# A change to a kernel

A Trainium2 kernel in raw Bass. Each change is traced through the code before it is run; then its result is given, and at the end why.

## The inputs

From the reference program:

~~~python
D_MODEL = 1024
BATCH = 1
SEQ = 256
DEPTH = 1
CHUNK = 64
P_DIM = 256
SB_HEAD_DIM = 64
SB_WIDTH = 3 * D_MODEL // 8
SB_HEADS = SB_WIDTH // SB_HEAD_DIM
SB_QBLOCK = 128
ML_HEADS = 4
ML_WIDTH = 3 * D_MODEL // 8
ML_HEAD_DIM = ML_WIDTH // ML_HEADS
CONV_K = 4
SGU_WIDTH = D_MODEL - SB_WIDTH - ML_WIDTH
SGU_GROUPS = 4
SGU_GROUP_DIM = SGU_WIDTH // SGU_GROUPS
SGU_BLOCK = 128
IN_SPLITS = (SB_WIDTH, SB_WIDTH, SB_WIDTH, ML_WIDTH, ML_WIDTH, ML_WIDTH, ML_WIDTH, ML_HEADS, ML_HEADS, SGU_WIDTH, SGU_WIDTH)
N_IN = 3 * SB_WIDTH + 4 * ML_WIDTH + 2 * ML_HEADS + 2 * SGU_WIDTH
N_GROUPS = 4
EXPERTS_PER_GROUP = 8
N_EXPERTS = N_GROUPS * EXPERTS_PER_GROUP
TOP_K = 2
D_EXPERT = D_MODEL // 4
MOE_BLOCK = 512
EPS = 1e-6
F32 = jnp.float32
CONV_WIDTH = D_MODEL
CONV_TAPS = 31
DIFF_HEADS = 8
DIFF_HEAD_DIM = 64
DIFF_V_DIM = 2 * DIFF_HEAD_DIM
QK_WIDTH = DIFF_HEADS * 2 * DIFF_HEAD_DIM
ATTN_WIDTH = DIFF_HEADS * DIFF_V_DIM
ROPE_THETA = 500000.0
Q_BLOCK = 128
TOP_K_2 = 8
def setup_inputs(seed=0):
    out = dict(first_inputs(seed))
    for name, value in second_inputs(seed + 1).items():
        if name != "x":
            out[name + "_2"] = value
    return out
def setup_inputs(seed=0):
    import zlib
    import numpy as np
    out = dict(_drawn_inputs(seed))
    spreads = {}
    factors = {'conv_b': 3.664,
     'igate_b': 46.644,
     'sgu_ln_b': 3.869,
     'router_gb': 3.415,
     'router_eb': 2.961,
     'ple_norm_g': 2.904,
     'norm1_g_2': 2.667,
     'conv_dw_b_2': 4.176,
     'conv_ln_g_2': 3.118,
     'conv_ln_b_2': 7.364,
     'b_pw2_2': 5.397,
     'q_norm_g_2': 4.268,
     'k_norm_g_2': 5.502,
     'lambda_q1_2': 124.96,
     'lambda_k1_2': 124.312,
     'lambda_q2_2': 7.469,
     'lambda_k2_2': 4.346,
     'subln_g_2': 2.757}
    for name, (base, spread) in spreads.items():
        noise = np.random.default_rng([zlib.crc32(name.encode()), seed]).standard_normal(out[name].shape)
        drawn = base * np.exp(spread * noise) if base else spread * noise
        out[name] = __import__('jax').numpy.asarray(drawn.astype(out[name].dtype))
    for name, factor in factors.items():
        out[name] = (out[name] * factor).astype(out[name].dtype)
    return out
~~~

## The kernel

This version passes the check below. Parts that the changes do not touch are left out, as marked.

~~~python
import contextlib
import math
import numpy as np
import concourse.bass as bass
from concourse import mybir
F32 = mybir.dt.float32
I32 = mybir.dt.int32
BF16 = mybir.dt.bfloat16
F32R = mybir.dt.float32r
ALU = mybir.AluOpType
ACT = mybir.ActivationFunctionType
AX = mybir.AxisListType
P = 128
T = 256
TT = T // P
D = 1024
KC = D // P
# ... lines 18 to 35 left out
PER = 4
# ... lines 37 to 39 left out
ACC, BG, BT, BD = 0, 4, 5, 6
ROUND_INT = float(2 ** 23)
LOG_EXP = "natural_log_exp_and_others"
# ... lines 43 to 59 left out
def wait_if(eng, sem, value):
    if not isinstance(value, int) or value > 0:
        eng.wait_ge(sem, value)
# ... lines 63 to 69 left out
def moe_sp_first(sp, m, ev, first, last):
    for s in range(first, last):
        slot = m.gu_slot(s)
        if m.before[slot]:
            sp.wait_ge(ev(m.before[slot][0]), m.before[slot][1])
        m.load_gu(sp, slot, fixed_expert(m, place(s)), ev(f"w_in{slot}"))
# ... lines 76 to 78 left out
def moe_sp(sp, m, ev):
# ... lines 80 to 121 left out
        both = [sp.value_load(m.lst[0:1, bass.ds(g + (2 + j) * JOBS, 1)], min_val=0, max_val=m.E - 1) for j in range(2)]
# ... lines 123 to 129 left out
    with sp.If(n > m.FIXED):
        pair(m.FIXED, m.begin[m.NQ - 1])
        with sp.Fori(0, (m.most - m.FIXED) // 8) as c:
            with sp.If(n > c * 8 + m.FIXED + 1):
                with sp.Fori(0, 8) as k:
# ... lines 135 to 157 stand in the diff
    loose = dict(allow_small_or_imprecise_dtypes=True)
    at = m.rank_at.rearrange("p (i j) -> p i j", j=PER)
    pool.iota(at[:, :, 0:2], pattern=[[2, NQ], [1, 2]], base=PINNED // 2, channel_multiplier=0, **loose)
# ... lines 161 to 197 left out
def moe_act(act, m, ev, ps):
    def rows_out(at, r):
        act.wait_ge(ev(m.p + "T"), at)
        act.copy(m.xsT[:, 4 * r:4 * r + 4, :].rearrange("p a b -> p (a b)"), ps[:, BT, :]).then_inc(ev(m.p + "Te"), 1)
    rows_out(1, 0)
    rows_out(2, 1)
# ... lines 204 to 210 stand in the diff
        act.wait_ge(ev(m.p + "down"), g * 2 + 1)
        act.activation(m.ys[:, 0:512], ps[:, BD, :], ACT.Copy, scale=m.sc[:, 1:2]).then_inc(ev(m.p + "ya"), 1)
    rounds(act, m, ev, one)
def moe_dve(dve, m, ev, ps, shared=None):
    E = m.E
    def columns(experts, firsts):
        for j in range(PER):
            dve.tensor_tensor(m.oneh[:, :, JOB * j:JOB * j + JOB], firsts[j // 2].unsqueeze(1).to_broadcast([P, TT, JOB]),
                              m.pos[:, :, experts[j]].to_broadcast([P, TT, JOB]), ALU.is_equal)
            dve.tensor_copy(m.tgs[:, :, 1 + j:2 + j], m.gate[:, :, experts[j]])
        dve.drain()
        dve.tensor_copy(m.oneb, m.oneh)
        dve.drain().then_inc(ev(m.p + "oneh"), 1)
# ... lines 224 to 231 left out
        which = [fixed_expert(m, PER * i + j) for j in range(PER)]
        columns([slice(e, e + 1) for e in which], [m.iota[:, chunk:chunk + JOB]] * 2)
    def slot_columns():
# ... lines 235 to 248 stand in the diff
    dve.tensor_copy(m.order, ps[:, BD, 0:E])
    dve.drain()
    dve.tensor_copy(m.lst[0:1, m.L_X:m.L_X + E], m.order[0:1, :])
# ... lines 252 to 255 left out
    job_lists(dve, m, ev)
    dve.wait_ge(ev(m.p + "jobrows"), 1)
    dve.tensor_copy(m.lst[0:1, 0:4 * JOBS], ps[0:1, BD + 1, 0:4 * JOBS])
# ... lines 259 to 265 stand in the diff
        dve.drain().then_inc(ev(m.p + "hTe"), 1)
        wait_if(dve, ev(m.p + "comb"), g)
        dve.tensor_scalar(m.S, m.iota[:, T:2 * T], m.sc[:, 0:1], None, ALU.is_equal).then_inc(ev(m.p + "S"), 1)
# ... lines 269 to 271 left out
        dve.tensor_scalar(m.ys[:, 512:1024], ps[:, BD + 1, :], m.sc[:, 1:2], None, ALU.mult)
# ... lines 273 to 275 left out
        dve.tensor_copy(m.sc, m.scn)
        dve.drain()
        dve.tensor_tensor(m.low, m.ys, m.high.bitcast(F32), ALU.subtract)
        dve.drain().then_inc(ev(m.p + "split"), 1)
    rounds(dve, m, ev, one)
# ... lines 281 to 287 stand in the diff
        for c in range(4):
            f = slice((4 * r + c) * P, (4 * r + c + 1) * P)
            for part in range(3):
# ... lines 291 to 303 left out
    pe.wait_ge(ev(m.p + "oneh"), 1)
# ... lines 305 to 313 left out
    def one(g, gu, down, gu_here=(), down_here=()):
# ... lines 315 to 331 left out
        pe.wait_ge(ev(m.p + "oneh"), g + 2)
        pick(0)
        if not isinstance(g, int) or g > 0:
            pe.wait_ge(ev(m.p + "S"), g)
            pe.wait_ge(ev(m.p + "split"), g)
            combine()
        pe.wait_ge(ev(m.p + "hid"), g + 1)
# ... lines 339 to 341 left out
        last.then_inc(ev(m.p + "hT"), 1)
# ... lines 343 to 375 left out
    pe.wait_ge(ev(m.p + "split"), total)
# ... lines 377 to 388 left out
        last = pe.matmul(ps[0:E, BT, 0:1], m.mask[:, t, :], m.ones[:, 0:1], start=(t == 0), stop=(t == TT - 1))
# ... lines 390 to 412 left out
def job_lists(dve, m, ev):
# ... lines 414 to 431 left out
    dve.tensor_tensor_reduce(out=m.junk, in0=m.past, in1=m.end, scale=1.0, scalar=0.0, op0=ALU.mult, op1=ALU.max,
                             accum_out=start)
# ... lines 434 to 438 left out
    dve.tensor_tensor_reduce(out=m.junk, in0=m.begun, in1=m.lim, scale=1.0, scalar=0.0, op0=ALU.mult, op1=ALU.add,
                             accum_out=lim)
    dve.drain()
    dve.tensor_tensor_reduce(out=m.junk, in0=m.begun, in1=m.base, scale=1.0, scalar=0.0, op0=ALU.mult, op1=ALU.add,
                             accum_out=base)
# ... lines 444 to 467 left out
def build_program(nc, A, out):
    ctx = contextlib.ExitStack()
    with ctx:
        def sb(name, shape, dt=F32):
            return ctx.enter_context(nc.sbuf_tensor(name, shape, dt))
        sems = {}
        def ev(name):
            if name not in sems:
                sems[name] = nc.alloc_semaphore(name=name)
            return sems[name]
# ... lines 478 to 483 left out
        x_tm = sb("x_tm", [P, TT, D])
        WORK = 16032
        big = sb("big", [P, TT * D + KC * T + WORK])
        hn_tm = big[:, 0:TT * D].rearrange("p (t d) -> p t d", t=TT)
        hT = big[:, TT * D:TT * D + KC * T].rearrange("p (k t) -> p k t", k=KC)
        work = big[:, TT * D + KC * T:]
        dring = big[:, 0:DOWN_SLOTS * 2 * D].rearrange("p (s x) -> p s x", s=DOWN_SLOTS)
        DOWNS = DOWN_SLOTS * 2 * D - TT * D - KC * T
        pcol = sb("pcol", [P, 1])
        group = sb("group", [P, PER])
        ident = sb("ident", [P, P])
# ... lines 495 to 504 left out
        stat = sb("stat", [P, 64])
        eps_c = sb("eps_c", [P, 1])
        EPSC = eps_c[:, 0:1]
        parts = sb("parts", [P, TT, D], F32R)
# ... lines 509 to 516 left out
        ps = ctx.enter_context(nc.psum_tensor("ps", [P, 8, 512], F32))
        def carver(at=0):
            at = [at]
            def take(name, shape):
                n = 1
                for d in shape[1:]:
                    n *= d
                v = work[0:shape[0], at[0]:at[0] + n]
                at[0] += n
                assert at[0] <= WORK, (name, at[0])
                if len(shape) == 3:
                    v = v.rearrange("p (a b) -> p a b", a=shape[1])
                if len(shape) == 4:
                    v = v.rearrange("p (a b c) -> p a b c", a=shape[1], b=shape[2])
                return v
# ... lines 532 to 555 left out
        def moe_buffers(prefix, E, group_rounds, beyond):
            m = Moe()
            take = carver(DOWNS)
# ... lines 559 to 567 left out
            m.iota, m.tok, m.tokens = iota[:], tok, hn_tm
            m.ident, m.ones, m.before_tri = ident[:], ones[:, 0:P], tri[:]
            m.pcol, m.group, m.dring = pcol[:, 0:1], group[:], dring
            gu7 = take("gu7", [P, 4096])
            m.gu_data = lambda slot: ring[:, slot, 0:4096] if slot < RING else gu7
            m.lists = take("lists", [P, JOBS * 4 + E + 1])
            m.lst = m.lists[0:1, :].bitcast(I32)
            m.L_X, m.L_ALL = JOBS * 4, JOBS * 4 + E
            m.pos = take("pos", [P, TT, E])
            m.mask = take("mask", [P, TT, E])
            m.gate = take("gate", [P, TT, E])
            m.rank_at, m.tie = take("rank_at", [P, E]), take("tie", [P, E])
            m.tie_col, m.key_col, m.rank = (take(n, [P, 1]) for n in ("tie_col", "key_col", "rank"))
            m.seg, m.base, m.lim, m.end, m.past, m.begun, m.junk = (take(n, [P, 3 * m.NQ]) for n in (
                "seg", "base", "lim", "end", "past", "begun", "junk"))
            m.under = take("under", [P, 2 * m.NQ])
            m.order, m.sorted = take("order", [P, E]), take("sorted", [P, E])
            m.st = take("st", [P, 8])
            m.abcd, m.dif, m.job = take("abcd", [P, PER]), take("dif", [P, 2]), take("job", [P, 4])
            m.own = take("own", [P, PER])
# ... lines 588 to 594 stand in the diff
            m.hidT = m.front[:, 512:768].rearrange("p (a b) -> p a b", a=2)
# ... lines 596 to 602 stand in the diff
            m.rest = [m.ys, m.xsT.rearrange("p a b -> p (a b)")]
            m.side, m.take = take, carver()
            return m
        m1 = moe_buffers("a_", 32, [1, 2, 1, 1, 1, 1, 1, 1], 16)
        rw = m1.side("rw", [P, KC, 36])
        rb = m1.side("rb", [P, 36])
        g2row = sb("g2row", [P, D])
        bc1 = g2row[:]
        gl = m1.side("gl", [P, TT, 8])
        gv = m1.side("gv", [P, TT, 8])
        gr = m1.side("gr", [P, TT, 8])
        gm = m1.side("gm", [P, TT, 4])
        el = m1.side("el", [P, TT, 32])
        er = m1.side("er", [P, TT, 32])
        v8 = m1.side("v8", [P, TT, 8])
        p_tm = first_only[:, 0:TT * 256].rearrange("p (t d) -> p t d", t=TT)
        pT = m1.take("pT", [P, 2, T])
        pg = m1.take("pg", [P, TT, D])
        def load_gu1(eng, slot, e, sem):
            for j, w in enumerate((A["w_gate"], A["w_up"])):
                eng.dma_start(m1.gu_data(slot)[:, 2048 * j:2048 * j + 2048],
                              w[0][bass.ds(e, 1)].rearrange("o (p k) n -> p (o k n)", p=P)).then_inc(sem, 16)
        m1.load_gu, m1.gu_inc, m1.w_down = load_gu1, 32, A["w_down"][0]
        m1.gu = lambda slot, k: m1.gu_data(slot).rearrange("p (j k n) -> p j k n", j=2, k=KC)[:, :, k, :]
# ... lines 627 to 659 left out
        m2 = moe_buffers("b_", 64, [1, 2, 3] + [2] * 10 + [1] * 3, 48)
# ... lines 661 to 672 left out
        m2.load_gu, m2.gu_inc, m2.w_down = load_gu2, 16, A["w_exp_down_2"][0]
        m2.gu = lambda slot, k: m2.gu_data(slot)[:, k * 512:(k + 1) * 512]
# ... lines 675 to 711 left out
        add_moe(m1)
        L_PLE = [add_load(colblock(A["ple_gate_w"][0], n * 512, 512), KC, 512, "ple_g", TT + n + 1) for n in range(2)]
        L_PROJ = add_load(A["ple_proj_w"][0].rearrange("(k p) n -> p k n", p=P), 2, D, "ple_p", 4)
# ... lines 715 to 723 left out
        L_SD = add_load(A["w_sh_down_2"][0].rearrange("(k p) n -> p k n", p=P), 2, D, "sh_d", 1)
        add_moe(m2)
# ... lines 726 to 732 left out
        def norm(act, ready, name, preload=True):
            if preload:
                act.preload_act_table_set(LOG_EXP)
# ... lines 736 to 746 stand in the diff
                kw = {} if gain is None else dict(scale=cols[:, gain + c:gain + c + 1])
                act.activation(hT[:, c, :], ps[:, bank0 + c // 2, (c % 2) * T:(c % 2 + 1) * T], ACT.Copy, **kw)
            act.drain().then_inc(ev(done), 1)
        def modulated_out(act, name, done, gain, shift):
            for c in range(KC):
                act.wait_ge(ev(name), c // 2 + 1)
                act.activation(hT[:, c, :], ps[:, 4 + c // 2, (c % 2) * T:(c % 2 + 1) * T], ACT.Identity,
                               scale=mcols[:, gain + c:gain + c + 1], bias=mcols[:, shift + c:shift + c + 1])
            act.drain().then_inc(ev(done), 1)
        def scale_rows(dve, name, done, gain=None, out=hn_tm):
            for t in range(TT):
                dve.wait_ge(ev(name), t + 1)
                if gain is None:
                    last = dve.tensor_scalar(out[:, t, :], x_tm[:, t, :], stat[:, 4 + t:5 + t], None, ALU.mult)
                else:
                    last = dve.scalar_tensor_tensor(out[:, t, :], x_tm[:, t, :], stat[:, 4 + t:5 + t], gain, ALU.mult,
                                                    ALU.mult)
                last.then_inc(ev(done), 1)
        def arrived(pe, i):
            pe.wait_ge(ev(f"w_in{loads[i]['slot']}"), loads[i]["here"])
        def transposes(pe, src, bank0, name, ready=None):
            for t in range(TT):
                if ready:
                    pe.wait_ge(ev(ready), t + 1)
                for c in range(KC):
                    last = pe.transpose(ps[:, bank0 + c // 2, (c % 2) * T + t * P:(c % 2) * T + (t + 1) * P],
                                        src[:, t, c * P:(c + 1) * P], ident[:])
                    if t == TT - 1 and c % 2:
                        last.then_inc(ev(name), 1)
        with nc.Block() as first:
            @first.sync
            def _(sp):
                xv = A["x"][0].rearrange("(t p) d -> p t d", p=P)
                for t in range(TT):
                    sp.dma_start(x_tm[:, t, :], xv[:, t, :]).then_inc(ev("x_in"), 16)
# ... lines 782 to 791 left out
                rowdma(rows96[32:40, :], A["conv_b"][0].rearrange("(j c) -> j c", c=MLD))
                sp.dma_start(gate_w[:], colblock(w_in, 2688, 8)).then_inc(ev("gatew_in"), 16)
                sp.dma_start(gate_b[:, 0:1], A["igate_b"].rearrange("a h -> h a")).then_inc(ev("gatew_in"), 16)
# ... lines 795 to 816 stand in the diff
                for i in [L_PROJ] + L_PLE + L_A[0:1]:
                    load(sp, i)
                sp.wait_ge(ev("a_acc"), 1)
# ... lines 820 to 823 left out
                def vec(v, n=D):
                    return v.to_broadcast([P, n])
                def chunk_rows(v):
                    return v.rearrange("o (c p) -> (o c) p", p=P)
                sp.wait_ge(ev("mod_out0"), 16 * 6)
                sp.wait_ge(ev("mod_out1"), 16 * 6)
                for j, v in enumerate((A["conv_dw_b_2"], A["conv_ln_g_2"], A["conv_ln_b_2"], A["norm1_g_2"],
                                       mod[:, D:2 * D], mod[:, 0:D], A["norm2_g_2"], mod[:, 4 * D:5 * D],
                                       mod[:, 3 * D:4 * D])):
# ... lines 833 to 846 left out
            def _(pool):
# ... lines 848 to 906 left out
                pool.wait_ge(ev("h2_ready"), TT)
                moe_pool(pool, m1, ev)
            @first.scalar
            def _(act):
# ... lines 911 to 918 left out
                act.activation(stat[:, 4:6], stat[:, 2:4], ACT.Exp, scale=-0.5).then_inc(ev("rstd1"), 1)
                act.wait_ge(ev("rows_T"), 1)
# ... lines 921 to 923 left out
                for c in range(KC):
                    act.wait_ge(ev("h_T"), c // 2 + 1)
                    act.activation(hT[:, c, :], ps[:, c // 2, (c % 2) * T:(c % 2 + 1) * T], ACT.Copy,
                                   scale=cols[:, R_N1 + c:R_N1 + c + 1])
                act.drain().then_inc(ev("hT_ready"), 1)
                act.activation(stat[:, 16:24], cols[:, R_C:R_C + 8], ACT.Exp, scale=-1.0).then_inc(ev("c_exp"), 1)
                g = 0
                def take(dst, view, func=ACT.Copy, **kw):
                    nonlocal g
                    act.wait_ge(ev("proj"), g + 1)
                    act.activation(dst, view(ps[:, g % 4, :]), func, **kw).then_inc(ev("proj_evac"), 1)
                    g += 1
# ... lines 936 to 953 left out
                def conv_silu():
                    act.wait_ge(ev("conv"), 1)
                    act.activation(qkT, qkT, ACT.Silu).then_inc(ev("qk_ready"), 1)
                    act.preload_act_table_set(LOG_EXP)
                    act.dma_start(sgw, A["sgu_w"][0].rearrange("g t s -> t g s")).then_inc(ev("sgu_in"), 16)
                    act.dma_start(lnb[:, 0, :], A["sgu_ln_g"].to_broadcast([P, SGW])).then_inc(ev("sgu_in"), 16)
                    act.dma_start(lnb[:, 1, :], A["sgu_ln_b"].to_broadcast([P, SGW])).then_inc(ev("sgu_in"), 16)
                def gate_ln():
# ... lines 962 to 965 left out
                    act.activation(gT[:, 4, :], gT[:, 3, :], ACT.Ln, bias=1.0).then_inc(ev("f_ln"), 1)
                def ada(n):
# ... lines 968 to 970 left out
                    act.copy(modst[:, n % 2, :], ps[0:1, (3, 7)[n % 2], :]).then_inc(ev("ada_out"), 1)
                def rstd(at, n, ready, name, width):
# ... lines 973 to 976 left out
                    act.activation(stat[:, at:at + n], stat[:, at:at + n], ACT.Exp, scale=-0.5).then_inc(ev(name), 1)
                for h in range(SBH):
# ... lines 979 to 986 left out
                    act.activation(spt[:, h % 2, :], spt[:, h % 2, :], ACT.Ln, bias=1.0).then_inc(ev("sb_ln"), 1)
# ... lines 988 to 993 left out
                    act.activation(amt[:, h % 2, :], zb, ACT.Exp).then_inc(ev("sb_weights"), 1)
                    if h == 1:
                        gate_ln()
                    if h == 5:
                        act.wait_ge(ev("g_scan"), 1)
                        act.activation(gT[:, 6, :], gT[:, 6, :], ACT.Exp).then_inc(ev("g_exp"), 1)
# ... lines 1000 to 1005 left out
                act.copy(gcol, ps[:, 2, 0:16].rearrange("p (t c) -> p t c", t=TT))
                act.drain().then_inc(ev("gcol_ready"), 1)
                for h in range(MLH):
# ... lines 1009 to 1012 left out
                    act.activation(dmt[:, h % 2, 0:T], bb, ACT.Exp, bias=gcol[:, 0, h:h + 1])
                    act.activation(dmt[:, h % 2, T:T + P], bb[:, P:T], ACT.Exp, bias=gcol[:, 1, h:h + 1])
                    act.drain().then_inc(ev("ml_decay"), 1)
                    if h == 1:
                        act.wait_ge(ev("sb_y"), SBH)
                        for t in range(TT):
                            act.activation(parts[:, t, 0:SBW], ps[:, t, 0:SBW], ACT.Square, accum_out=stat[:, 48 + t:49 + t])
# ... lines 1020 to 1022 left out
                for t in range(TT):
                    act.activation(parts[:, t, 0:SGW], hn_tm[:, t, SBW + MLW:D], ACT.Square, accum_out=stat[:, 50 + t:51 + t])
                act.drain()
                rstd(50, 2, None, "yc_rstd", SGW)
                rstd(24, 8, "yb_ss", "yb_rstd", MLD)
                for c in range(KC):
                    act.wait_ge(ev("y_T"), c // 2 + 1)
# ... lines 1030 to 1038 stand in the diff
                act.drain().then_inc(ev("g_expd"), 1)
                act.wait_ge(ev("e_shift"), 1)
                act.activation(er, er, ACT.Exp).then_inc(ev("e_expd"), 1)
                moe_act(act, m1, ev, ps)
                act.wait_ge(ev("p_T"), 1)
                act.copy(pT.rearrange("p a b -> p (a b)"), ps[:, 6, :]).then_inc(ev("pT_ready"), 1)
                norm(act, "h3_ready", "rstd3")
                chunks_out(act, "h3_T", "h3T_ready", R_PLE, 0)
# ... lines 1047 to 1051 left out
                norm(act, "h4_ready", "rstd4")
                act.preload_act_table_set(LOG_EXP)
            @first.vector
            def _(dve):
# ... lines 1056 to 1059 left out
                for t in range(TT):
                    dve.tensor_scalar(hn_tm[:, t, :], x_tm[:, t, :], stat[:, 4 + t:5 + t], None,
# ... lines 1062 to 1069 left out
                dve.tensor_copy(crep[:], cact[:].unsqueeze(2).to_broadcast([P, KC, 32])).then_inc(ev("crep_ready"), 1)
# ... lines 1071 to 1148 left out
                dve.tensor_tensor(v3, v3, lnb[:, 1:2, :].to_broadcast([P, TT, SGW]), ALU.add).then_inc(ev("sgu_v"), 1)
# ... lines 1150 to 1188 left out
                for t in range(TT):
                    dve.tensor_tensor(scratch[:, t, 0:MLW], hn_tm[:, t, SBW:SBW + MLW], hn_tm[:, t, SBW:SBW + MLW], ALU.mult)
                dve.drain()
                for t in range(TT):
                    dve.tensor_reduce(stat[:, 24 + 4 * t:28 + 4 * t],
# ... lines 1194 to 1196 left out
                for t in range(TT):
                    dve.tensor_scalar(yc[:, t, :], yc[:, t, :], stat[:, 50 + t:51 + t], None, ALU.mult)
                dve.wait_ge(ev("yb_rstd"), 1)
                for t in range(TT):
                    dve.tensor_tensor(hb[:, t], hb[:, t],
                                      stat[:, 24 + 4 * t:28 + 4 * t].unsqueeze(2).to_broadcast([P, MLH, MLD]), ALU.mult)
                dve.drain()
                dve.tensor_tensor(hn_tm[:, :, SBW:SBW + MLW], hn_tm[:, :, SBW:SBW + MLW], ob, ALU.mult)
                dve.drain().then_inc(ev("y_ready"), TT)
                dve.wait_ge(ev("mod_out0"), 16 * 6)
                dve.wait_ge(ev("mod_out1"), 16 * 6)
                for t in range(TT):
                    for n in range(2):
                        dve.wait_ge(ev("o_proj"), 2 * t + n + 1)
# ... lines 1211 to 1227 stand in the diff
                dve.drain()
                dve.tensor_copy(gv[:, :, 0:1], v8[:, :, 0:1])
                dve.drain()
                for t in range(TT):
                    dve.match_replace(gr[:, t, :], gv[:, t, :], gl[:, t, :], -FAR)
                dve.drain()
                dve.tensor_tensor(gm, gr[:, :, 0:4], gl[:, :, 0:4], ALU.not_equal)
                dve.drain()
                dve.tensor_tensor(gl, gl, v8[:, :, 0:1].to_broadcast([P, TT, 8]), ALU.subtract)
                dve.tensor_scalar(gm, gm, BIG, -BIG, ALU.mult, ALU.add)
                dve.drain().then_inc(ev("g_shift"), 1)
                e4 = el.rearrange("p t (g e) -> p t g e", g=4)
                for t in range(TT):
                    dve.tensor_tensor(e4[:, t], e4[:, t], gm[:, t, :].unsqueeze(2).to_broadcast([P, 4, 8]), ALU.add)
                dve.drain()
                for t in range(TT):
                    dve.max(v8[:, t, :], el[:, t, :])
# ... lines 1245 to 1247 left out
                for t in range(TT):
                    dve.match_replace(er[:, t, :], gv[:, t, :], el[:, t, :], -FAR)
                dve.drain()
                dve.tensor_tensor(m1.mask, er, el, ALU.not_equal)
                dve.drain().then_inc(ev("a_mask"), 1)
                dve.tensor_tensor(er, el, v8[:, :, 0:1].to_broadcast([P, TT, 32]), ALU.subtract).then_inc(ev("e_shift"), 1)
# ... lines 1254 to 1287 left out
            def _(pe):
# ... lines 1289 to 1291 left out
                pe.transpose(ps[0:MLD, 7, 64:104], rows96[:], ident[0:40, 0:40]).then_inc(ev("rows_T"), 1)
# ... lines 1293 to 1418 left out
                for h in range(MLH):
                    ml_y(h)
                    if h == 0:
                        ml_m(1)
                    if h + 2 < MLH:
# ... lines 1424 to 1445 stand in the diff
                moe_pe(pe, m1, ev, ps)
                def ple_project(t):
                    w = loads[L_PROJ]["dst"]
                    for n in range(2):
# ... lines 1450 to 1454 left out
                for c in range(2):
                    for t in range(TT):
                        last = pe.transpose(ps[:, 6, c * T + t * P:c * T + (t + 1) * P], p_tm[:, t, c * P:(c + 1) * P], ident[:])
# ... lines 1458 to 1462 left out
                transposes(pe, hn_tm, 0, "h3_T", "hn3_ready")
                ple_project(1)
                pe.wait_ge(ev("h3T_ready"), 1)
                for t in range(TT):
                    for n in range(2):
                        arrived(pe, L_PLE[n])
                        w = loads[L_PLE[n]]["dst"]
                        for k in range(KC):
                            last = pe.matmul(ps[:, 2 * n + t, :], hT[:, k, t * P:(t + 1) * P], w[:, k, :], start=(k == 0),
# ... lines 1472 to 1477 left out
        with nc.Block() as second:
            @second.sync
            def _(sp):
# ... lines 1481 to 1490 left out
                sp.dma_start(bcu[:, 1, :], vec(mod[:, 2 * D:3 * D])).then_inc(ev("bcu_in"), 16)
# ... lines 1492 to 1502 left out
                sp.dma_start(g2row[:], vec(mod[:, 5 * D:6 * D])).then_inc(ev("g2_in"), 16)
# ... lines 1504 to 1526 left out
            def _(act):
                def gate_out(g):
                    act.wait_ge(ev("gates2"), g + 1)
                    dst = (ga, gc)[g // 4]
                    act.copy(dst[:, g % 2, (g % 4) // 2 * 512:(g % 4) // 2 * 512 + 512], ps[:, gate_bank(g), :]).then_inc(
# ... lines 1532 to 1540 left out
                for g in range(12):
                    act.wait_ge(ev("qkv"), g + 1)
                    dst = (q_tm, k_tm, v_tm)[g // 4]
                    act.copy(dst[:, g % 2, (g % 4) // 2 * 512:(g % 4) // 2 * 512 + 512], ps[:, 4 + g % 4, :]).then_inc(
                        ev("qkv_out"), 1)
                    if g == 3:
                        act.drain()
                        act.activation(qk_sq, q_tm, ACT.Square).then_inc(ev("qk_sq"), 1)
# ... lines 1549 to 1554 left out
                act.activation(st2[:, 64:66], st2[:, 64:66], ACT.Exp).then_inc(ev("lam_exp"), 1)
                for j in range(2):
                    s32 = st2[:, 32 * j:32 * j + 32]
                    act.wait_ge(ev("qk_ss"), j + 1)
                    if j == 0:
                        act.activation(qk_sq, k_tm[:], ACT.Square).then_inc(ev("qk_sq"), 1)
                    act.activation(s32, s32, ACT.Ln, scale=1.0 / AD, bias=EPSC)
                    act.drain()
                    act.activation(s32, s32, ACT.Exp, scale=-0.5).then_inc(ev("qk_rstd"), 1)
# ... lines 1564 to 1574 left out
                def weights(h):
                    act.wait_ge(ev("at_max"), h + 1)
                    for mp in range(2):
                        for t, (a, b) in enumerate(((0, P), (P, 3 * P))):
                            v = pbuf[:, h % 2, mp, a:b]
                            j = 4 * (h % 2) + 2 * mp + t
                            act.activation(v, v, ACT.Exp, scale=AD ** -0.5, bias=st2[:, 72 + j:73 + j],
                                           accum_out=st2[:, 80 + j:81 + j])
# ... lines 1583 to 1585 left out
                act.activation(gc_c, convT, ACT.Square).then_inc(ev("c_sq"), 1)
                for h in range(AH):
                    if h + 1 < AH:
                        weights(h + 1)
                    if h == 0:
                        gate_out(3)
                        act.wait_ge(ev("c_ss"), 1)
                        act.activation(lnm, ps[:, 1, 0:T], ACT.Ln, scale=1.0 / D, bias=EPSC)
                        act.drain()
                        act.activation(lnm, lnm, ACT.Exp, scale=-0.5).then_inc(ev("c_rstd"), 1)
# ... lines 1596 to 1598 left out
                    act.copy(aT, ps[:, 2, 0:3 * P]).then_inc(ev("at_Te"), 1)
                    if h == 0:
                        act.wait_ge(ev("c_norm"), 1)
                        for c in range(KC):
                            act.activation(convT[:, c, :], convT[:, c, :], ACT.Silu, scale=cc[:, KC + c:KC + c + 1],
                                           bias=cc[:, 2 * KC + c:2 * KC + c + 1])
                        act.drain().then_inc(ev("s_ready"), 1)
                        act.preload_act_table_set(LOG_EXP)
                act.wait_ge(ev("o_ss"), 1)
                act.activation(st2[:, 0:16], st2[:, 0:16], ACT.Ln, scale=1.0 / (2 * AD), bias=EPSC)
                act.drain()
                act.activation(st2[:, 0:16], st2[:, 0:16], ACT.Exp, scale=-0.5).then_inc(ev("o_rstd"), 1)
                for gt in (ga, gc):
                    act.activation(gt, gt, ACT.Sigmoid).then_inc(ev("gates_sig"), 1)
                chunks_out(act, "y2_T", "y2T_ready")
                norm(act, "h5_ready", "rstd6")
                modulated_out(act, "h6_T", "h6T_ready", S2_SC, S2_SH)
# ... lines 1616 to 1622 stand in the diff
                moe_act(act, m2, ev, ps)
            @second.vector
            def _(dve):
# ... lines 1626 to 1630 left out
                for g, sc in ((S_G, S_SC), (S2_G, S2_SC)):
                    dve.scalar_tensor_tensor(mcols[:, sc:sc + KC], mcols[:, sc:sc + KC], 1.0, mcols[:, g:g + KC], ALU.add, ALU.mult)
                dve.drain().then_inc(ev("mod_cols"), 1)
                scale_rows(dve, "rstd5", "hn5_ready")
# ... lines 1635 to 1719 left out
                def maxima(h):
                    dve.wait_ge(ev("at_s"), h + 1)
                    for mp in range(2):
                        for t, (a, b) in enumerate(((0, P), (P, 3 * P))):
                            j = 4 * (h % 2) + 2 * mp + t
                            dve.tensor_tensor_reduce(out=pbuf[:, h % 2, mp, a:b], in0=ps[:, 4 + 2 * (h % 2) + mp, a:b],
                                                     in1=cmask[:, a:b], scale=1.0, scalar=-3e38, op0=ALU.add, op1=ALU.max,
                                                     accum_out=st2[:, 72 + j:73 + j])
# ... lines 1728 to 1797 left out
                for t in range(TT):
                    for n in range(2):
# ... lines 1800 to 1803 left out
                        dve.tensor_tensor(x_tm[:, t, half], x_tm[:, t, half], v_tm[:, t, half], ALU.add)
                    dve.drain().then_inc(ev("h5_ready"), 1)
                scale_rows(dve, "rstd6", "hn6_ready", None, x_hat)
                dve.drain()
                for t in range(TT):
                    dve.tensor_tensor(hn_tm[:, t, :], x_hat[:, t, :], bc2[:, 0, :], ALU.mult)
                dve.drain()
                for t in range(TT):
# ... lines 1812 to 1818 stand in the diff
                dve.tensor_tensor(cho, scr, rb2.unsqueeze(1).to_broadcast([P, TT, 64]), ALU.add)
                dve.drain()
# ... lines 1821 to 1869 left out
                for t in range(TT):
                    for n in range(2):
# ... lines 1872 to 1874 left out
                        dve.tensor_tensor(out_tm[:, t, half], out_tm[:, t, half], x_tm[:, t, half], ALU.add).then_inc(
                            ev("out_ready"), 1)
            @second.tensor
            def _(pe):
# ... lines 1879 to 1888 left out
                pe.transpose(ps[:, 0, 256:256 + 9 * KC], crows, ident[0:9 * KC, 0:9 * KC]).then_inc(ev("dw_T"), 1)
# ... lines 1890 to 2038 left out
~~~

## The check

Each version is built for the chip and then run in the instruction-level simulator with its race detector on. The run must end, and the outputs must be finite and agree with the reference within bounds. A version can fail by a data race, a semaphore race, a deadlock, NaN or inf, wrong values, a read of memory that it has not written, or a refusal by the build. The simulator fills memory that was never written with NaN and refuses most reads of bytes that still belong to an earlier tile.

## Change 1, to the kernel above

~~~diff
--- before.py
+++ after.py
@@ -135,23 +135,23 @@
                     g = c * 8 + k + (m.FIXED + 1)
                     with sp.If(n > g):
                         pair(g, g)
-def token_parts(dve, m, ev):
-    for t in range(TT):
+def token_parts(dve, m, ev, tiles):
+    for t in tiles:
         dve.tensor_copy(m.tok3[:, t, :].rearrange("q (k p) -> q k p", k=KC), m.tokens[:, t, :].rearrange("q (p k) -> q k p", k=KC))
     dve.drain()
-    for t in range(TT):
+    for t in tiles:
         dve.tensor_tensor(m.rest[t].rearrange("q (k p) -> q k p", k=KC), m.tokens[:, t, :].rearrange("q (p k) -> q k p", k=KC),
                           m.tok3[:, t, :].rearrange("q (k p) -> q k p", k=KC), ALU.subtract)
     dve.drain()
-    for t in range(TT):
+    for t in tiles:
         dve.tensor_copy(m.tok3[:, TT + t, :], m.rest[t])
     dve.drain()
-    for t in range(TT):
+    for t in tiles:
         dve.tensor_tensor(m.rest[t], m.rest[t], m.tok3[:, TT + t, :], ALU.subtract)
-    dve.drain().then_inc(ev(m.p + "rest"), 1)
-def last_part(act, m, ev):
-    act.wait_ge(ev(m.p + "rest"), 1)
-    for t in range(TT):
+    dve.drain().then_inc(ev(m.p + "rest"), len(tiles))
+def last_part(act, m, ev, tiles):
+    for t in tiles:
+        act.wait_ge(ev(m.p + "rest"), t + 1)
         act.copy(m.tok3[:, 2 * TT + t, :], m.rest[t]).then_inc(ev(m.p + "tok3"), 1)
 def moe_pool(pool, m, ev):
     E, NQ = m.E, m.NQ
@@ -204,7 +204,13 @@
     def one(g):
         wait_if(act, ev(m.p + "hid"), g)
         act.wait_ge(ev(m.p + "gu"), g + 1)
-        act.activation(m.sg, ps[:, BG, 0:256], ACT.Silu).then_inc(ev(m.p + "silu"), 1)
+        if m.scaled:
+            if isinstance(g, int):
+                act.wait_ge(ev(m.p + "sc1"), 1)
+            wait_if(act, ev(m.p + "split"), g)
+            act.activation(m.sg, ps[:, BG, 0:256], ACT.Silu, scale=m.sc[:, 2:3]).then_inc(ev(m.p + "silu"), 1)
+        else:
+            act.activation(m.sg, ps[:, BG, 0:256], ACT.Silu).then_inc(ev(m.p + "silu"), 1)
         rows_out(g * 2 + 3, 0)
         rows_out(g * 2 + 4, 1)
         wait_if(act, ev(m.p + "split"), g)
@@ -235,14 +241,18 @@
         dve.tensor_copy(m.scn[:, 0:1], ps[:, BG, 256:257])
         dve.tensor_tensor_reduce(out=m.own, in0=ps[:, BG, 257:257 + PER], in1=m.group, scale=1.0, scalar=0.0, op0=ALU.mult,
                                  op1=ALU.add, accum_out=m.scn[:, 1:2])
+        if m.scaled:
+            dve.tensor_copy(m.scn[:, 2:3], ps[:, BG, 257 + PER:258 + PER])
     positions(dve, m, ev, ps)
     dve.tensor_copy(m.tgs[:, :, 0], m.tok[:])
+    if m.scaled:
+        dve.tensor_copy(m.tgs[:, :, 1 + PER], m.scaled)
     pinned(0)
     ranks(dve, m, ev)
     dve.wait_ge(ev(m.p + "ip"), 1)
     slot_columns()
     dve.drain().then_inc(ev(m.p + "sc0"), 1)
-    dve.tensor_copy(m.sc, m.scn)
+    dve.tensor_copy(m.sc, m.scn).then_inc(ev(m.p + "sc1"), 1)
     if shared:
         shared()
     dve.wait_ge(ev(m.p + "permp"), 1)
@@ -259,7 +269,11 @@
     dve.drain().then_inc(ev(m.p + "list"), 1)
     def one(g):
         dve.wait_ge(ev(m.p + "silu"), g + 1)
-        dve.tensor_tensor(m.hid, m.sg, ps[:, BG, 256:512], ALU.mult).then_inc(ev(m.p + "hid"), 1)
+        if m.scaled:
+            dve.scalar_tensor_tensor(m.hid, ps[:, BG, 256:512], m.sc[:, 2:3], m.sg, ALU.mult, ALU.mult).then_inc(
+                ev(m.p + "hid"), 1)
+        else:
+            dve.tensor_tensor(m.hid, m.sg, ps[:, BG, 256:512], ALU.mult).then_inc(ev(m.p + "hid"), 1)
         dve.wait_ge(ev(m.p + "hT"), g + 1)
         dve.tensor_copy(m.hidT.rearrange("p a b -> p (a b)"), ps[:, BG, 0:256])
         slot_columns()
@@ -281,7 +295,7 @@
 def moe_pe(pe, m, ev, ps, shared=None):
     def slots():
         for t in range(TT):
-            last = pe.matmul(ps[:, BG, 256:257 + PER], m.oneh[:, t, :], m.tgs[:, t, :],
+            last = pe.matmul(ps[:, BG, 256:256 + m.tgs.shape[2]], m.oneh[:, t, :], m.tgs[:, t, :],
                              start=(t == 0), stop=(t == TT - 1), skip_group_check=True)
         return last
     def pick(r):
@@ -588,7 +602,8 @@
             m.oneh = take("oneh", [P, TT, P])
             m.oneb = take("oneb", [P, TT, P // 2]).bitcast(BF16)
             m.tok3 = take("tok3", [P, 3 * TT, D // 2]).bitcast(BF16)
-            m.tgs = take("tgs", [P, TT, 1 + PER])
+            m.scaled = stat[:, 4:6] if prefix == "a_" else None
+            m.tgs = take("tgs", [P, TT, 1 + PER + (1 if m.scaled else 0)])
             m.xsT = take("xsT", [P, KC, P])
             m.front = take("front", [P, 768])
             m.sg, m.hid = m.front[:, 0:256], m.front[:, 256:512]
@@ -596,7 +611,7 @@
             m.counts, m.numbers = m.hidT[:, 0, :], m.hidT[:, 1, :]
             m.key, m.more, m.perm = (m.sg[:, E * r:E * r + E] for r in range(3))
             m.picked = m.hid[:, 0:3 * E].rearrange("p (j i) -> p j i", j=PER)
-            m.sc, m.scn = take("sc", [P, 2]), take("scn", [P, 2])
+            m.sc, m.scn = take("sc", [P, 3]), take("scn", [P, 3])
             m.S = slot_tok[:]
             m.ys = take("ys", [P, D])
             m.high, m.low = parts[:, 0, :], parts[:, 1, :]
@@ -736,11 +751,13 @@
             for t in range(TT):
                 if ready:
                     act.wait_ge(ev(ready), t + 1)
-                act.activation(parts[:, t, :], x_tm[:, t, :], ACT.Square, accum_out=stat[:, t:t + 1])
-                act.drain()
-                act.activation(stat[:, 2 + t:3 + t], stat[:, t:t + 1], ACT.Ln, scale=1.0 / D, bias=EPSC)
-                act.drain()
-                act.activation(stat[:, 4 + t:5 + t], stat[:, 2 + t:3 + t], ACT.Exp, scale=-0.5).then_inc(ev(name), 1)
+                norm_tile(act, t, name)
+        def norm_tile(act, t, name):
+            act.activation(parts[:, t, :], x_tm[:, t, :], ACT.Square, accum_out=stat[:, t:t + 1])
+            act.drain()
+            act.activation(stat[:, 2 + t:3 + t], stat[:, t:t + 1], ACT.Ln, scale=1.0 / D, bias=EPSC)
+            act.drain()
+            act.activation(stat[:, 4 + t:5 + t], stat[:, 2 + t:3 + t], ACT.Exp, scale=-0.5).then_inc(ev(name), 1)
         def chunks_out(act, name, done, gain=None, bank0=4):
             for c in range(KC):
                 act.wait_ge(ev(name), c // 2 + 1)
@@ -795,22 +812,24 @@
                 sp.dma_start(gate_b[:, 1:2], A["fgate_b"].rearrange("a h -> h a")).then_inc(ev("gatew_in"), 16)
                 for i in range(RING):
                     load(sp, i)
+                sp.dma_start(bc1, A["norm2_g"].to_broadcast([P, D])).then_inc(ev("n2_in"), 16)
                 sp.wait_ge(ev("bada_zero"), 1)
                 sp.dma_start(bada[0:12, :], A["b_ada_2"][0].rearrange("(n c) -> n c", c=512)).then_inc(ev("bada_in"), 16)
                 for i in range(RING, N_MIX):
                     load(sp, i)
                 moe_sp_first(sp, m1, ev, 0, PER)
                 sp.wait_ge(ev("proj_all"), 1)
-                sp.wait_ge(ev("h1_ready"), TT)
-                sp.dma_start(bc1, A["norm2_g"].to_broadcast([P, D])).then_inc(ev("n2_in"), 16)
+                sp.wait_ge(ev("y_ready"), TT)
+                sp.wait_ge(ev("mod_out0"), 16 * 6)
+                sp.wait_ge(ev("mod_out1"), 16 * 6)
                 sp.dma_start(rw[:, :, 0:4], A["router_gw"][0].rearrange("(k p) n -> p k n", p=P)).then_inc(ev("rw_in"), 16)
                 sp.dma_start(rw[:, :, 4:36], A["router_ew"][0].rearrange("(k p) n -> p k n", p=P)).then_inc(ev("rw_in"), 16)
                 sp.dma_start(rb[:, 0:4], A["router_gb"].to_broadcast([P, 4])).then_inc(ev("rw_in"), 16)
                 sp.dma_start(rb[:, 4:36], A["router_eb"].to_broadcast([P, 32])).then_inc(ev("rw_in"), 16)
-                moe_sp_first(sp, m1, ev, PER, m1.before_downs)
                 moe_sp_first(sp, m1, ev, RING, GU_SLOTS)
                 load_first_down(sp, m1, ev, 2)
                 load_first_down(sp, m1, ev, 3)
+                moe_sp_first(sp, m1, ev, PER, m1.before_downs)
                 sp.dma_start(p_tm, A["p"][0, 0].rearrange("(t p) d -> p t d", p=P)).then_inc(ev("p_in"), 16)
                 moe_sp(sp, m1, ev)
                 sp.dma_start(bc1, A["final_g"].rearrange("(a d) -> a d", a=1).to_broadcast([P, D])).then_inc(ev("fg_in"), 16)
@@ -1030,9 +1049,16 @@
                     act.activation(hT[:, c, :], ps[:, 4 + c // 2, (c % 2) * T:(c % 2 + 1) * T], ACT.Copy,
                                    scale=cols[:, R_YG + c:R_YG + c + 1])
                 act.drain().then_inc(ev("yT_ready"), 1)
-                norm(act, "h1_ready", "rstd2")
-                chunks_out(act, "h2_T", "h2T_ready")
-                last_part(act, m1, ev)
+                act.preload_act_table_set(LOG_EXP)
+                for t in range(TT):
+                    act.wait_ge(ev("h1_ready"), t + 1)
+                    norm_tile(act, t, "rstd2")
+                    for b in range(4):
+                        act.wait_ge(ev("h2_T"), 4 * t + b + 1)
+                        act.copy(hT[:, 2 * b:2 * b + 2, t * P:(t + 1) * P],
+                                 ps[:, 4 + b, :].rearrange("p (c t) -> p c t", c=2)[:, :, t * P:(t + 1) * P])
+                    act.drain().then_inc(ev("h2T_ready"), 1)
+                    last_part(act, m1, ev, (t,))
                 act.wait_ge(ev("g_shift"), 1)
                 for t in range(TT):
                     act.activation(gr[:, t, :], gl[:, t, :], ACT.Exp, accum_out=stat[:, 16 + t:17 + t])
@@ -1211,17 +1237,21 @@
                         dve.tensor_tensor(x_tm[:, t, n * 512:(n + 1) * 512], ps[:, 2 * n + t, :],
                                           x_tm[:, t, n * 512:(n + 1) * 512], ALU.add)
                     dve.drain().then_inc(ev("h1_ready"), 1)
-                dve.wait_ge(ev("n2_in"), 16)
-                scale_rows(dve, "rstd2", "h2_ready", bc1)
-                dve.drain()
-                token_parts(dve, m1, ev)
+                    if t == 0:
+                        dve.wait_ge(ev("n2_in"), 16)
+                    dve.tensor_tensor(hn_tm[:, t, :], x_tm[:, t, :], bc1, ALU.mult)
+                    dve.drain().then_inc(ev("h2_ready"), 1)
+                    token_parts(dve, m1, ev, (t,))
                 dve.memset(gl[:, :, 4:8], -BIG)
                 dve.memset(gv, FAR)
                 dve.wait_ge(ev("rw_in"), 64)
+                dve.wait_ge(ev("rstd2"), TT)
                 for t in range(TT):
                     dve.wait_ge(ev("router"), t + 1)
-                    dve.tensor_tensor(gl[:, t, 0:4], ps[:, 4 + t, 0:4], rb[:, 0:4], ALU.add)
-                    dve.tensor_tensor(el[:, t, :], ps[:, 4 + t, 4:36], rb[:, 4:36], ALU.add)
+                    dve.scalar_tensor_tensor(gl[:, t, 0:4], ps[:, 4 + t, 0:4], stat[:, 4 + t:5 + t], rb[:, 0:4], ALU.mult,
+                                             ALU.add)
+                    dve.scalar_tensor_tensor(el[:, t, :], ps[:, 4 + t, 4:36], stat[:, 4 + t:5 + t], rb[:, 4:36], ALU.mult,
+                                             ALU.add)
                 dve.drain()
                 for t in range(TT):
                     dve.max(v8[:, t, :], gl[:, t, :])
@@ -1424,22 +1454,33 @@
                         ml_s(h + 2)
                 transposes(pe, hn_tm, 4, "y_T", "y_ready")
                 pe.wait_ge(ev("yT_ready"), 1)
+                def rows_T(t):
+                    pe.wait_ge(ev("h2_ready"), t + 1)
+                    for c in range(KC):
+                        last = pe.transpose(ps[:, 4 + c // 2, (c % 2) * T + t * P:(c % 2) * T + (t + 1) * P],
+                                            hn_tm[:, t, c * P:(c + 1) * P], ident[:])
+                        if c % 2:
+                            last.then_inc(ev("h2_T"), 1)
+                def route(t):
+                    pe.wait_ge(ev("h2T_ready"), t + 1)
+                    for k in range(KC):
+                        last = pe.matmul(ps[:, 4 + t, 0:36], hT[:, k, t * P:(t + 1) * P], rw[:, k, :], start=(k == 0),
+                                         stop=(k == KC - 1))
+                    last.then_inc(ev("router"), 1)
                 for t in range(TT):
                     for n in range(2):
+                        if (t, n) == (TT - 1, 1):
+                            rows_T(0)
                         w = loads[L_OUT[n]]["dst"]
                         arrived(pe, L_OUT[n])
                         for k in range(KC):
                             last = pe.matmul(ps[:, 2 * n + t, :], hT[:, k, t * P:(t + 1) * P], w[:, k, :],
                                              start=(k == 0), stop=(k == KC - 1))
                         last.then_inc(ev("o_proj"), 1)
-                transposes(pe, hn_tm, 4, "h2_T", "h2_ready")
-                pe.wait_ge(ev("h2T_ready"), 1)
                 pe.wait_ge(ev("rw_in"), 64)
-                for t in range(TT):
-                    for k in range(KC):
-                        last = pe.matmul(ps[:, 4 + t, 0:36], hT[:, k, t * P:(t + 1) * P], rw[:, k, :], start=(k == 0),
-                                         stop=(k == KC - 1))
-                    last.then_inc(ev("router"), 1)
+                route(0)
+                rows_T(1)
+                route(1)
                 for b in range(4):
                     pe.matmul(ps[:, b, :], zero[:], iota[:], start=True, stop=True)
                 route_lists_pe(pe, m1, ev, ps)
@@ -1616,7 +1657,7 @@
                 for t in range(TT):
                     act.wait_ge(ev("router2"), t + 1)
                     act.activation(scr[:, t, :], ps[:, t, 0:64], ACT.Sigmoid).then_inc(ev("scores"), 1)
-                last_part(act, m2, ev)
+                last_part(act, m2, ev, range(TT))
                 for k in range(2):
                     act.wait_ge(ev("sh_gu"), k + 1)
                     act.activation(shs[:, k, :], ps[:, SH[k], 0:T], ACT.Silu).then_inc(ev("sh_silu"), 1)
@@ -1812,7 +1853,7 @@
                     dve.tensor_tensor(hn_tm[:, t, :], hn_tm[:, t, :], bc2[:, 1, :], ALU.add)
                 dve.drain().then_inc(ev("h6_ready"), 1)
                 dve.wait_ge(ev("h6_T"), 4)
-                token_parts(dve, m2, ev)
+                token_parts(dve, m2, ev, range(TT))
                 dve.wait_ge(ev("rw2_in"), 32)
                 dve.memset(g1v[:, :, 4, :], FAR)
                 dve.wait_ge(ev("scores"), 2)
~~~

### Trace

1. The diff, in order.
 - `token_parts` and `last_part` take `tiles`; `rest` counts tiles.
 - `moe_act.one` gains a Silu scale `m.sc[:, 2:3]` and waits on `sc1` and `split`.
 - `slot_columns` copies PSUM column 261 to `scn[:, 2:3]`; `tgs` gains a column from `m.scaled`; the first `sc` copy increments `sc1`.
 - The hidden product takes `m.sc[:, 2:3]`; `slots` widens with `tgs`.
 - Buffers: `tgs`, `sc` and `scn` grow; `scaled` is `stat[:, 4:6]` for `a_` only.
 - `norm_tile` is split out.
 - SP loads `bc1` early, gates `rw`/`rb` on `y_ready` and `mod_out`, and moves the `PER` loads later.
 - ACT runs norm, `hT` copies and `last_part` per tile.
 - DVE multiplies by gain only, then scales router logits by `stat[:, 4+t]`.
 - PE has `rows_T` and `route` per tile, in banks 4 to 7.
 - m2 passes `range(TT)`.

2. Tile counts. For m1, `rest` gains 1 at t=0 and 1 at t=1, and `last_part` waits for `t + 1`. For m2 it gains 2 at once, and the waits are 1 and 2. `tok3` still gains one per tile. These counts agree.

3. Does the scale arrive before Silu? For g=0, ACT waits `sc1` at 1, raised by `dve.tensor_copy(m.sc, m.scn)`, which follows `dve.drain()` after `slot_columns()`. For later g it waits `split` at g, raised by a drain after the copy into `sc`. DVE's next overwrite of `sc` in `one(g)` follows its wait on `silu` g+1, so ACT's read is finished. The DVE product reads `sc` after the same wait. The order holds.

4. Can the new `split` wait cycle? ACT's Silu g waits for DVE's end of round g-1. That needs `ya` and `down` of round g-1, which ACT reaches before round g. PE already waits `split` at g before `hid` at g+1. No cycle appears in the printed lines.

5. Values and shapes. Slots hold one token each, so column 261 is that token's rstd, and an empty slot gives 0. `256 + 6` is 262, inside BG. Silu(rstd·gate) and rstd·up reproduce normalised tokens, since `hn_tm` is now x·gain. The router uses (logit·rstd)+bias, with a `[P, 1]` scalar. One PSUM tensor input per DVE instruction keeps the rule of the Trainium skill's PSUM page. `stat[:, 4:6]` is read into `tgs` after DVE passed `rstd2` at 2.

6. m2 has no `scaled`, yet `sc` and `scn` are 3 wide, and the copy reads `scn` column 2, which m2 never writes. Could it be never-written memory? Relative to m1, m2's offset moves by 32 (lists), 192 (pos, mask, gate), 64 (rank_at, tie), 168 (seven NQ arrays), 16 (under) and 64 (order, sorted), less 2 for `tgs`: 534. That lies inside m1's `ys`, whose 1024 columns ACT and DVE both fill in the first block. The bytes are written, and m2 uses that column nowhere.

7. Growth of `work`: tgs +2, sc +1, scn +1 words for m1, and +2 for m2: at most 16 bytes. DOWN_SLOTS and JOBS are left out, so the total cannot be formed; the growth is tiny.

8. SP. `bc1` is `g2row`, a separate tensor, so the early load meets no printed earlier user. `rw` lies in `work`; it now follows `y_ready` at 2, raised after the mixer's last printed DVE products, plus both `mod_out` waits. The remaining o-projection reads `hT` and its loads. First downs 2 and 3 start past the 4096 words of `hn_tm` and `hT`. Whether a left-out mixer reader survives there is not shown.

9. PE order: o_proj (0,0), (0,1), (1,0), then `rows_T(0)` waiting `h2_ready` at 1, then (1,1). DVE reaches `h2_ready` 1 with `o_proj` at 2, so no stall. ACT waits `h2_T` 1..4 for t=0 and 5..8 for t=1; PE raises exactly eight.

10. `hT` reuse. ACT writes columns 0:128 at t=0 after `h1_ready` 1, hence after both o_proj groups of t=0; (1,0) and (1,1) read columns 128:256. At t=1 ACT writes those after `h1_ready` 2. Bytes stay apart.

11. Banks during t=0. ACT reads bank 4+b after `h2_T` b+1 while PE moves to the next bank. Then `route(0)` waits `h2T_ready` 1 and writes bank 4, columns 0:36, raising `router` to 1. Next comes `rows_T(1)`: c=0 writes bank 4 columns 128:256, c=1 writes bank 4 columns 384:512. Its only wait is `h2_ready` at 2.

12. Does anything hold DVE's read of `ps[:, 4, 0:36]` away from those writes? DVE raises `h2_ready` to 2, runs `token_parts` for t=1, then waits `rw_in` 64, `rstd2` 2 and `router` at `t + 1`, which is 1. `router` 1 precedes `rows_T(1)` on PE. `rstd2` 2 comes from `norm_tile` on ACT, before its `h2_T` 5 wait, so it carries no order from the new transposes. `rw_in` comes from SP. DVE's read and PE's writes of bank 4 have no order either way, and neither do DVE's read and ACT's t=1 copy from bank 4.

13. Bytes are disjoint, but the Trainium skill's PSUM page says that two engines on one bank and quadrant collide even at disjoint columns, reads against reads included. All partitions are used here, so every quadrant is shared. With late `rw_in`, PE issues `route(0)` and `rows_T(1)` back to back while DVE wakes on `router` 1: direct overlap. With early `rw_in`, `token_parts` may delay DVE past the transposes, but that is timing. Previously both tiles' transposes and copies ended before either route, and the second route used bank 5.

14. t=1: `route(1)` writes bank 5 after `h2T_ready` 2, and DVE reads it at `router` 2 while PE goes to banks 0 to 3. That read closes.

15. The scale path, counts and buffer reuse close on printed lines. What stays open is bank 4 between DVE's first logit read and PE's second-tile transposes, along with ACT's copies. Forecast: a PSUM bank conflict, with the doubt that likely timing keeps the accesses apart and their bytes do not overlap.

Verdict before the run: it fails with a data race (chance of passing: 42 in 100).

### Result

The version failed with a data race.

~~~text
PsumBankConflict: PSUM bank conflict (core 0): DVE READ(ps) and the earlier Activation READ(ps) both use PSUM bank 4, partitions 0-31, and nothing orders them: the earlier instruction is Activation instruction #124 and engine DVE is only synchronized with Activation instructions through #123.
Prior Instruction I-1467 : ACT TensorCopy wait:S[h2_T]>=5 out=[dt.float32@big_set+2176:[[20128, 128], [256, 2], [1, 128]]] in=[dt.float32@ps_set+2176:[[4096, 128], [256, 2], [1, 128]]] 
Current Instruction I-1869 : DVE TensorScalarPtr wait:S[router]>=1 out=[dt.float32@big_set+19800:[[20128, 128], [1, 4]]] in=[dt.float32@ps_set+2048:[[4096, 128], [1, 4]], dt.float32@stat_set+4:[[64, 128], [1, 1]], dt.float32@big_set+19764:[[20128, 128], [1, 4]]] op0=AluOpType.mult reverse0=False op1=AluOpType.add reverse1=False apply_transpose=False is_tensor_scalar_addr=False is_scalar_tensor_tensor=True is_tensor_tensor_scan=False negate_second_output=False 
~~~

## Trying a fix

Steps 12 and 13 found this: I-1869 is the first-tile logit read of `ps` bank 4 after `router` 1, I-1467 ACT's second-tile copy after `h2_T` 5. Logits need banks outside 4 to 7; banks 0 and 2 serve if the zeroing matmuls wait for DVE.

~~~diff
--- before.py
+++ after.py
@@ -1249,7 +1249,7 @@
                 for t in range(TT):
                     dve.wait_ge(ev("router"), t + 1)
-                    dve.scalar_tensor_tensor(gl[:, t, 0:4], ps[:, 4 + t, 0:4], stat[:, 4 + t:5 + t], rb[:, 0:4], ALU.mult,
+                    dve.scalar_tensor_tensor(gl[:, t, 0:4], ps[:, 2 * t, 0:4], stat[:, 4 + t:5 + t], rb[:, 0:4], ALU.mult,
                                              ALU.add)
-                    dve.scalar_tensor_tensor(el[:, t, :], ps[:, 4 + t, 4:36], stat[:, 4 + t:5 + t], rb[:, 4:36], ALU.mult,
+                    dve.scalar_tensor_tensor(el[:, t, :], ps[:, 2 * t, 4:36], stat[:, 4 + t:5 + t], rb[:, 4:36], ALU.mult,
                                              ALU.add)
                 dve.drain()
@@ -1465,5 +1465,5 @@
                     pe.wait_ge(ev("h2T_ready"), t + 1)
                     for k in range(KC):
-                        last = pe.matmul(ps[:, 4 + t, 0:36], hT[:, k, t * P:(t + 1) * P], rw[:, k, :], start=(k == 0),
+                        last = pe.matmul(ps[:, 2 * t, 0:36], hT[:, k, t * P:(t + 1) * P], rw[:, k, :], start=(k == 0),
                                          stop=(k == KC - 1))
                     last.then_inc(ev("router"), 1)
@@ -1482,4 +1482,5 @@
                 rows_T(1)
                 route(1)
+                pe.wait_ge(ev("g_shift"), 1)
                 for b in range(4):
                     pe.matmul(ps[:, b, :], zero[:], iota[:], start=True, stop=True)
~~~

DVE finished with banks 0 and 2 before `h1_ready` 1, and `h2_ready` 1 carries that to PE before either route. Its logit reads then meet neither the transposes nor ACT's copies, and `g_shift` orders them before banks 0 to 3 are zeroed. Printed lines before `g_shift` need nothing later from PE, so no cycle appears. The earlier `rw` load, the moved weight loads or a left-out reader of `work` may still hide a second fault. Chance of passing: 72 in 100.

The patched version passed the check.

The run confirms that logits in banks 0 and 2, with the zeroing behind `g_shift`, pass the simulator; the patched version was not run on a chip. It cures the fault and keeps the per-tile interleaving. The wait is wider than needed: `g_shift` comes after the group selection, and banks 1 and 3 wait too, although `h2_ready` 2 already covers them. That gives up the zeroing's overlap with that DVE work. No hunk was tested alone.

## Why change 1 failed

The deciding rule is in the Trainium skill's PSUM page: two engines on one bank and quadrant collide even when both only read. It measures wrong data and error 1004 on overlap, so a chip run would go wrong when the accesses coincide. Before the change, both tiles' transposes and `chunks_out` ended before either route, under `h2T_ready`.

The trace in hindsight. Steps 11 to 13 decided it, and they hold. The failure settles step 15's doubt about timing for the checker: missing order is enough.

Recounted, step 6's growth is 536 − 2 = 534 and lands in `ys`, and step 9's `h2_T` reaches eight. The patched version's pass clears, in the simulator, the doubts of steps 7 and 8 on space and on left-out readers.

For what PE writes after `route(1)`, step 14 looks only at banks 0 to 3. A printed TensorE matmul, whose function header is left out, also writes `ps[0:E, BT, 0:1]`, bank 5, and any wait before it is left out. The kernel above has that matmul and the second tile's logits in bank 5 too, and it passed, so nothing here speaks against step 14. In the patched version the logits are no longer in bank 5. They are in banks 0 and 2, which the zeroing matmuls overwrite, so that zeroing then needed a wait.

To carry over. When a change interleaves per-tile stages that shared a PSUM bank one after another, check for each bank and 32-partition quadrant that waits, directly or through another engine, separate every engine's access to one tile's result from the other engines' accesses for the next tile, disjoint columns and reads included.
